# A change to a kernel

A Trainium2 kernel in raw Bass. Each change is traced through the code before it is run; then its result is given, and at the end why.

## The inputs

From the reference program:

~~~python
D_MODEL = 1024
BATCH = 1
SEQ = 256
DEPTH = 2
GRID_W = 64
CTX_LEN = 256
EPS = 1e-6
ROPE_THETA = 10000.0
Q_BLOCK = 128
FOURIER_WIDTH = D_MODEL // 4
FOURIER_GROUPS = 4
FOURIER_GROUP_DIM = FOURIER_WIDTH // FOURIER_GROUPS
DIFF_WIDTH = D_MODEL - FOURIER_WIDTH
DIFF_HEAD_DIM = 64
DIFF_V_DIM = 2 * DIFF_HEAD_DIM
DIFF_HEADS = DIFF_WIDTH // DIFF_V_DIM
IN_WIDTH_EVEN = 3 * DIFF_WIDTH + FOURIER_WIDTH
ATTN_SCALE = DIFF_HEAD_DIM ** -0.5
LAMBDA_STD = 0.1
CONV_WIDTH = 31
D_FF = -(-8 * D_MODEL // (3 * 256)) * 256
N_A_LAYERS = DEPTH // 2
N_B_LAYERS = DEPTH - N_A_LAYERS
D_RNN = D_MODEL
RG_HEADS = 4
RG_BLOCK = D_RNN // RG_HEADS
CONV_W = 4
RG_C = 8.0
HEAD_DIM = 128
N_HEADS = D_MODEL // HEAD_DIM
D_ATT = N_HEADS * HEAD_DIM
MOBA_BLOCK = 256
MOBA_TOPK = 3
Q_CHUNK = 16
NEG_INF = -1e30
_drawn_inputs = setup_inputs
def setup_inputs(seed=0):
    out = dict(first_inputs(seed))
    for name, value in second_inputs(seed + 1).items():
        if name != "x":
            out[name + "_2"] = value
    return out
def setup_inputs(seed=0):
    import zlib
    import numpy as np
    out = dict(_drawn_inputs(seed))
    spreads = {}
    factors = {'ev_lambda_q2': 8.0,
     'od_pw1_b': 8.0,
     'od_dw_b': 6.042,
     'od_ln_g': 3.55,
     'od_ln_b': 7.726,
     'od_pw2_b': 5.187,
     'norm_g_2': 5.685,
     'rg_conv_b_2': 7.574,
     'rg_b_a_2': 8.0,
     'rg_b_x_2': 8.0,
     'kv_norm_g_2': 8.0,
     'kv_mod_b_2': 8.0,
     'final_norm_g_2': 2.795}
    for name, (base, spread) in spreads.items():
        noise = np.random.default_rng([zlib.crc32(name.encode()), seed]).standard_normal(out[name].shape)
        drawn = base * np.exp(spread * noise) if base else spread * noise
        out[name] = jnp.asarray(drawn.astype(out[name].dtype))
    for name, factor in factors.items():
        out[name] = (out[name] * factor).astype(out[name].dtype)
    return out
~~~

## The kernel

This version passes the check below. Parts that the changes do not touch are left out, as marked.

~~~python
from contextlib import ExitStack
import concourse.bass as bass
from concourse import mybir
F32 = mybir.dt.float32
R32 = mybir.dt.float32r
BF16 = mybir.dt.bfloat16
ALU = mybir.AluOpType
ACT = mybir.ActivationFunctionType
AX_X = mybir.AxisListType.X
P = 128
D = 1024
KT = D // P
S = 256
# ... lines 14 to 22 left out
RG_CONV = 4
# ... lines 24 to 57 left out
ROW_GROUPS = [
    [("ada_b", 96), ("c", 8), ("c_ctx", 8), ("c_2", 8), ("final_g", 8)],
# ... lines 60 to 103 left out
def build(nc, t_in, out):
    with ExitStack() as ctx:
        sems = {}
        def sem(name):
            if name not in sems:
                sems[name] = ctx.enter_context(nc.semaphore(name))
            return sems[name]
# ... lines 111 to 120 left out
        job_sum = place("job_sum", [P, D], 112 * KB)
# ... lines 122 to 139 left out
        ones = small("ones", [P, P])
# ... lines 141 to 190 left out
        rot = place("rot", [P, 2, 512], S1)
# ... lines 192 to 226 left out
        RUP = S + RG_CONV - 1
        ru_pad = place("ru_pad", [P, KT, RUP], BIG)
        gT = place("gT", [P, KT, S], BIG + 9 * KB)
        rg_tok = place("rg_tok", [P, NT, 512], BIG + 17 * KB)
        uc = place("uc", [P, KT, S], BIG + 21 * KB)
        r_gate = place("r_gate", [P, KT, S], BIG + 29 * KB)
        i_gate = place("i_gate", [P, KT, S], BIG + 37 * KB)
        b_seq = place("b_seq", [P, KT, S], BIG)
        y_full = place("y_full", [P, KT, S], S1)
        rg_w = [place(f"rg_w{n}", [P, 4, 2, S], (96 + 8 * n) * KB) for n in range(2)]
        akT = place("akT", [P, KT, S], BIG)
        aqT = place("aqT", [P, KT, S], BIG + 8 * KB)
        av = place("av", [P, NT, D], BIG + 16 * KB)
        ag = place("ag", [P, NT, D], BIG + 24 * KB)
        a_tok = place("a_tok", [P, NT, 512], BIG + 32 * KB)
        ap_ = place("ap_", [P, 2, S], BIG + 36 * KB)
        apT = place("apT", [P, 2, NT, P], BIG + 38 * KB)
        ao = place("ao", [P, NT, D], BIG + 40 * KB)
        kv_full = place("kv_full", [P, KT, S], BIG + 40 * KB)
        last_gate = place("last_gate", [P, D], BIG)
        tmp = place("tmp", [P, 2, 512], BIG + 9 * KB)
        sq_half = place("sq_half", [P, 2, 512], BIG + 13 * KB)
        gate_dram = {name: nc.dram_tensor(f"gate_{name}", (1, D), F32, kind="Internal").ap()
# ... lines 250 to 255 stand in the diff
        s_step, s_sums, s_rows = sem("job_step"), sem("job_sums"), sem("job_rows")
        s_red, s_cols = sem("job_turned"), sem("job_cols")
        def kview(w, n=None):
            return w.rearrange("(k p) n -> p k n", p=P)
        def pc(name, k=0, n=1):
            return pcol[:, COL[name] + k:COL[name] + k + n]
        def mc(v, k=0, n=KT):
            return mcol[:, v * KT + k:v * KT + k + n]
        block = ctx.enter_context(nc.Block())
        @block.sync
        def _(sp):
            def load_unit(u, parts, i=None):
                n = u + ADA0
                if n >= N_LAND:
                    if n - N_LAND < ADA0:
                        sp.wait_ge(sem("ada0_used"), n - N_LAND + 1)
                    else:
                        sp.wait_ge(s_lo, at(n - N_LAND - ADA0 + 1, i, 6))
                slot = n % N_LAND
                for view, src in parts(w_land[slot]):
                    sp.dma_start(view, src).then_inc(landed[slot], 16)
            def cols_half(w, col, j):
                def parts(land):
# ... lines 279 to 347 left out
        def _(pool):
            pool.memset(silu_pad[:, :, :], 0.0).then_inc(sem("filled"), 1)
            pool.memset(ones[:, :], 1.0).then_inc(sem("filled"), 1)
# ... lines 351 to 368 left out
            def load_bias(q, src):
                for g in range(4):
                    pool.dma_start(row_bias[q][32 * g:32 * g + 32, :],
                                   src[:, 256 * g:256 * g + 256].broadcast_to([32, 256])).then_inc(sem("row_bias_in"), 16)
            def gate_rows(q):
                pool.wait_ge(sem("row_bias_in"), 64 * BIASES_IN[q])
                if q in (6, 12):
                    pool.wait_ge(sem("rows_kept"), 3 if q == 6 else 8)
                    rows = kept_rows[:, 512:768]
                else:
                    pool.wait_ge(s_rows, rows_upto(q))
                    rows = job_rows[:, :]
                pool.tensor_tensor(rows, rows, row_bias[q][:, :], ALU.add).then_inc(sem("gate_rows"), 1)
                store_rows(GATES[q], rows)
            def store_rows(name, rows):
                pool.wait_ge(sem("gate_rows"), SPREADS.index(name) + 1)
                for g in range(4):
                    pool.dma_start(gate_dram[name][0:1, 256 * g:256 * g + 256], rows[32 * g:32 * g + 1, :]).then_inc(sem("gate_out"), 16)
            def load_gate(name, dst):
                pool.wait_ge(sem("gate_out"), gate_stored("pw2b" if name == "pw2" else name))
                pool.dma_start(dst[:, :], gate_dram[name][0:1, :].broadcast_to([P, D])).then_inc(sem("gate_in"), 16)
            ada_b, mod_b = t_in["ada_b"], t_in["mod_b_2"]
            ada = [t_in["ada_w"][n] for n in range(2)]
            mod = [t_in["mod_w_2"][n] for n in range(2)]
            pow_half("n_x", NT)
            pow_half("n_ctx", NT)
            for q in range(3):
                load_job(q, ada[0], (q + 2) * D, range(2))
# ... lines 397 to 406 stand in the diff
            pow_half("sub", 12)
            pool.wait_ge(sem("four_ft"), 2)
            load_gate("out", gate)
            load_job(3, ada[0], 5 * D, range(2, 4))
            pool.wait_ge(sem("d_o"), 2 * HEADS)
            load_bias(3, ada_b[0:1, 5 * D:6 * D])
            load_bias(6, ada_b[1:2, 2 * D:3 * D])
            load_bias("pw2b", t_in["od_pw2_b"])
            def load_row(name, dst, landed_sem):
                src = t_in[name]
                if len(src.shape) == 1:
                    src = src.rearrange("(a n) -> a n", a=1)
                pool.dma_start(dst[:, :], src[0:1, :].broadcast_to([P, D])).then_inc(sem(landed_sem), 16)
            def zero_ffn():
                pool.memset(zeros[:, :], 0.0).then_inc(sem("zeros"), 1)
            pow_tiles("n_ffn0")
            load_job(4, ada[1], 0, range(2))
            zero_ffn()
            pool.wait_ge(*seen("lo", "sub", HEADS))
            pool.wait_ge(sem("four_y"), 1)
            pool.dma_start(taps[0:CONV, :], t_in["od_dw_w"][0]).then_inc(sem("conv_in"), 16)
            pool.dma_start(tap_waves[0:CONV, :], t_in["k_tap_waves"]).then_inc(sem("conv_in"), 16)
            pool.dma_start(few_waves[:, :, :], t_in["k_few_waves"].rearrange("(t p) n -> p t n", p=P)).then_inc(sem("conv_in"), 16)
            for h in range(2):
# ... lines 431 to 434 left out
            gate_rows(3)
# ... lines 436 to 440 left out
            gate_rows(6)
            pool.wait_ge(sem("gate_rows"), SPREADS.index("pw2") + 1)
            pool.tensor_tensor(kept_rows[:, 0:256], kept_rows[:, 512:768], row_bias["pw2b"][:, :], ALU.mult).then_inc(sem("gate_rows"), 1)
# ... lines 444 to 454 left out
            for n in range(2 * NT):
                t, cols = n // 2, slice(512 * (n % 2), 512 * (n % 2) + 512)
                pool.tensor_tensor(x[:, t, cols], x[:, t, cols], bias_rows[:, cols], ALU.add).then_inc(sem("x_bias"), 1)
# ... lines 458 to 463 left out
            load_bias(9, ada_b[1:2, 5 * D:6 * D])
            load_bias(12, mod_b[0:1, 2 * D:3 * D])
            load_bias(17, mod_b[1:2, 2 * D:3 * D])
            load_job(10, mod[0], 0, (2,))
            gate_rows(9)
# ... lines 469 to 476 left out
            gate_rows(12)
# ... lines 478 to 497 left out
            gate_rows(17)
# ... lines 499 to 504 left out
        def _(act):
# ... lines 506 to 513 left out
            def job_copy(q, i=None):
                act.wait_ge(s_sums, at(q + 1, i, 1))
                if q >= 4:
                    act.wait_ge(s_cols, at(cols_upto(q - 1), i, 1))
# ... lines 518 to 521 left out
                if i is not None:
                    act.activation(kept_rows[:, bass.ds(i * 256, 256)], COLS[:, 256:512], ACT.Copy).then_inc(sem("rows_kept"), 1)
                act.activation(job_rows[:, :], COLS[:, 256:512], ACT.Copy).then_inc(s_rows, 1)
# ... lines 525 to 549 left out
            def tile_hi(stage, full, hi, shift, banks, unit, residual_steps=None):
                def upper(t, k):
                    cols = slice(t * P, t * P + P)
                    act.wait_ge(*seen("tr", stage, KT * t + 8))
                    act.activation(full[:, k, cols], bank[banks[t][1]][:, P * (k - 4):P * (k - 4) + P], ACT.Identity,
                                   scale=a_col[:, k:k + 1], bias=mc(shift, k, 1)).then_inc(sem("act_full"), 1)
# ... lines 556 to 613 left out
            def turn_copy(dst, h0, nh, tok):
                n = turned[0]
                turned[0] += 1
                act.wait_ge(sem("turn"), n + 1)
                act.activation(dst[:, h0:h0 + nh, tok:tok + P],
# ... lines 619 to 628 left out
            for c in range(5):
# ... lines 630 to 656 left out
                        act.activation(k_ctx[:, t, :], bank[2 + t][:, :], ACT.Copy).then_inc(sem("in_act"), 1)
                if c == 3:
                    act.wait_ge(s_used, 8)
                    act.wait_ge(sem("turn"), 8)
                    for t in range(NT):
                        act.activation(k_ctx[:, t, 0:256], bank[2 + t][:, 0:256], ACT.Copy).then_inc(sem("in_act"), 1)
                        act.activation(v_tok[:, t, 0:256], bank[2 + t][:, 256:512], ACT.Copy).then_inc(sem("in_act"), 1)
            ITS = [(h, t) for h in range(HEADS) for t in range(NT)]
            def exps(n):
                for c in range(2):
# ... lines 667 to 669 left out
                    act.activation(prob[:, n % 2, c, :], bank[2 * (n % 2) + c][:, :], ACT.Exp, scale=0.125,
                                   bias=nb[:, n % 2, c:c + 1], accum_out=esum[:, n % 2, c:c + 1]).then_inc(sem("d_exp"), 1)
# ... lines 672 to 684 left out
                    act.activation(v_tok[:, (NT if src == 0 else 0) + t, 256:768], bank[6 + t][:, :], ACT.Copy).then_inc(sem("in_act"), 1)
# ... lines 686 to 750 left out
            def spectrum_out(c):
                act.wait_ge(sem("spec_mm"), c + 1)
                dst = spec[:, c, :] if c < 4 else few_spec[:, :]
                act.activation(dst, bank[6 + c % 2][:, :], ACT.Copy).then_inc(sem("spec_out"), 1)
# ... lines 755 to 774 left out
            act.activation(rln[:, :], bank[5][:, 0:S], ACT.Sqrt, scale=1.0 / D, bias=eps_col[:, 0:1]).then_inc(sem("ln_std"), 1)
            for k in range(KT):
                act.wait_ge(sem("ln_norm"), k + 1)
                act.activation(xfull[:, k, :], csq[:, k, :], ACT.Silu, scale=pc("od_ln_g", k),
                               bias=pc("od_ln_b", k)).then_inc(sem("full"), 1)
# ... lines 780 to 791 left out
            def rg_turned(c, func=ACT.Copy):
                act.wait_ge(sem("rg_in_turn"), c + 1)
                for g in range(2):
                    k = 4 * (c % 2) + 2 * g
                    dst = ru_pad[:, k:k + 2, RG_CONV - 1:RUP] if c < 2 else gT[:, k:k + 2, :]
                    act.activation(dst, bank[4 + g][:, :].rearrange("p (k s) -> p k s", k=2), func).then_inc(sem("rg_turned"), 1)
            def rg_sigmoids(g):
                n, h = RG_GROUPS[g]
                act.wait_ge(sem("rg_gates"), g + 1)
                for e in range(2):
                    k = 2 * h + e
                    src = bank[6 + g % 2][:, 256 * e:256 * e + 256]
                    if n == 0:
                        ins = act.activation(r_gate[:, k, :], src, ACT.Sigmoid, bias=pc("rg_b_a_2", k))
                    else:
                        ins = act.activation(i_gate[:, k, :], src, ACT.Tanh, scale=0.5, bias=half_bias[:, k:k + 1])
# ... lines 808 to 853 left out
            def copies(stage, c, dst):
# ... lines 855 to 860 left out
                for t in range(NT):
# ... lines 862 to 865 left out
                    else:
                        func = ACT.Copy if stage == "kv" else ACT.Silu
                        act.activation(dst[:, t, 512 * (c - 2):512 * (c - 2) + 512], bank[2 * (c % 2) + t][:, :],
                                       func).then_inc(sem(f"{stage}_rows"), 1)
            for stage, dst, turned_dst in (("kv", av, akT), ("att_in", ag, aqT)):
                if stage == "att_in":
                    full_hi("n_att", kv_full, xT_hi)
                for c in range(4 if stage == "kv" else 2):
                    copies(stage, c, dst)
# ... lines 875 to 883 left out
            def a_exp(n):
# ... lines 885 to 889 left out
                act.activation(ap_[:, n % 2, 0:keys], bank[2 + n % 2][:, 0:keys], ACT.Exp, scale=float(P) ** -0.5,
                               bias=nb[:, n % 2, 0:1], accum_out=esum[:, n % 2, 0:1]).then_inc(sem("a_exp"), 1)
            def gate_rows(c):
                act.wait_ge(s_used, base + 2 * c + 2)
                for t in range(NT):
                    act.activation(ag[:, t, 512 * (c - 2):512 * (c - 2) + 512], bank[t][:, :], ACT.Copy).then_inc(sem("att_in_rows"), 1)
            split_hi(base + 6)
            a_exp(0)
            for n, (h, t) in enumerate(A_ITS):
# ... lines 899 to 907 left out
                if n == 4:
                    gate_rows(2)
# ... lines 910 to 913 left out
                if n == 13:
                    gate_rows(3)
# ... lines 916 to 926 left out
        def _(dve):
# ... lines 928 to 938 left out
                                  w_hi[u % N_SPLIT][:, :].bitcast(F32), ALU.subtract).then_inc(s_lo, 1)
            def job_units(q, units, i=None):
                c = 0 if JOBS[q] < V_MOD0 else 2
                for j in units:
                    dve.wait_ge(a_landed[j % 2], at(16 * (2 * q + j // 2 + 1), i, 32))
                    for e in range(2):
                        n = 2 * j + e
                        w = a_land[j % 2][:, e * D:e * D + D]
                        if n == 0:
                            if q >= 1:
                                dve.wait_ge(s_sums, at(q, i, 1))
                            ins = dve.tensor_scalar(job_sum[:, :], w, silu_c[:, c, n:n + 1], None, ALU.mult)
                        else:
                            dve.wait_ge(s_step, at(8 * q + n, i, 8))
                            ins = dve.scalar_tensor_tensor(out=job_sum[:, :], in0=w, scalar=silu_c[:, c, n:n + 1],
                                                           in1=job_sum[:, :], op0=ALU.mult, op1=ALU.add)
                        ins.then_inc(s_step, 1)
            def job_cols(q, i=None):
                v = JOBS[q]
                dve.wait_ge(*((s_sums, q + 1) if q < 3 else (s_red, at(turned_upto(q), i, 1))))
                if i is None:
                    dst, bias = mcol[:, v * KT:v * KT + KT], pcol[:, v * KT + (32 if v >= V_MOD0 else 0):][:, 0:KT]
                else:
# ... lines 962 to 968 stand in the diff
                                  ALU.add).then_inc(s_cols, 1)
            def norm_stats(stage, src, dst, n=NT, width=D):
                dve.wait_ge(*seen("ss", stage, n))
                dve.tensor_scalar(ms[:, 0:n], ss[:, 0:n], 1.0 / width, EPS, ALU.mult, ALU.add).then_inc(sem("ms"), 1)
                dve.wait_ge(*seen("rstd", stage, 1))
                if dst is not None:
                    for t in range(NT):
                        dve.tensor_scalar(dst[:, t, :], src[:, t, :], rstd[:, t:t + 1], None, ALU.mult).then_inc(sem("xn"), 1)
            def mod_cols(g, v_scale):
                link(dve.scalar_tensor_tensor(out=a_col[:, :], in0=mc(v_scale), scalar=1.0, in1=g, op0=ALU.add, op1=ALU.mult))
            def full_lo(stage, full, hi, lo, banks, a, b, ks=range(KT), turns=2 * KT, whole=False):
                if whole:
                    dve.wait_ge(*seen("tr", stage, turns))
                def low(n):
                    dve.wait_ge(*seen("hi", stage, n + 1))
                    dve.tensor_tensor(lo[:, ks[n], :], full[:, ks[n], :], hi[:, ks[n], :].bitcast(F32),
                                      ALU.subtract).then_inc(sem("lo"), 1)
                for n, k in enumerate(ks):
                    if not whole and k % 2 == 0:
                        dve.wait_ge(*seen("tr", stage, 2 * k + 4))
                    src = banks[k // 2][:, 256 * (k % 2):256 * (k % 2) + 256]
                    if b is None:
                        ins = dve.tensor_scalar(full[:, k, :], src, a(k), None, ALU.mult)
                    else:
                        ins = dve.tensor_scalar(full[:, k, :], src, a(k), b(k), ALU.mult, ALU.add)
# ... lines 994 to 998 left out
            def residual(c, t, b, wait):
# ... lines 1000 to 1004 left out
                dve.tensor_tensor(x[:, t, cols], x[:, t, cols], part, ALU.add).then_inc(sem("xres"), 1)
            def tile_mean(stage, t, squares):
                dve.wait_ge(*seen("ss", stage, squares))
                mean_sq = ms[:, t:t + 1]
                if stage == "n_rg":
                    for c in range(2):
                        n = 2 * t + c
                        ins = dve.tensor_tensor_reduce(sq_half[:, n % 2, :], sq_half[:, n % 2, :], bias_gate[:, 512 * c:512 * c + 512],
                                                       1.0 / D, 0.0, ALU.mult, ALU.add, ss[:, 4 + n:5 + n])
# ... lines 1014 to 1016 left out
                    link(dve.tensor_tensor(ss[:, 8 + 2 * t:10 + 2 * t], halves[:, :, 2 * t], halves[:, :, 2 * t + 1], ALU.add))
                    link(dve.tensor_scalar(ms[:, 4 + t:5 + t], ss[:, 8 + 2 * t:9 + 2 * t], 1.0 / D, EPS, ALU.mult, ALU.add))
                    dve.scalar_tensor_tensor(out=mean_sq, in0=ms[:, 4 + t:5 + t], scalar=EPS, in1=ss[:, 9 + 2 * t:10 + 2 * t],
                                             op0=ALU.mult, op1=ALU.add).then_inc(sem("ms"), 1)
                else:
                    link(dve.tensor_tensor(mean_sq, ss[:, 2 * t:2 * t + 1], ss[:, 2 * t + 1:2 * t + 2], ALU.add))
                    dve.tensor_scalar(mean_sq, mean_sq, 1.0 / D, EPS, ALU.mult, ALU.add).then_inc(sem("ms"), 1)
# ... lines 1024 to 1032 left out
            def tile_operand(stage, full, hi, lo, shift, banks, between, unit, squares=2 * NT):
# ... lines 1034 to 1039 left out
                for n in range(NT * KT):
# ... lines 1041 to 1050 left out
                    if k < 4:
                        if k == 0:
                            dve.wait_ge(*seen("tr", stage, n + 4))
                        dve.tensor_scalar(full[:, k, t * P:t * P + P], bank[banks[t][0]][:, P * k:P * k + P],
                                          a_col[:, k:k + 1], mc(shift, k, 1), ALU.mult, ALU.add).then_inc(sem("full"), 1)
# ... lines 1056 to 1066 left out
            dve.tensor_tensor(ada_sel[:, :].rearrange("p (h c) -> p h c", h=2), by_group[:, 0, :, 0:2], by_group[:, 1, :, 0:2],
                              ALU.add).then_inc(sem("ada_sel"), 1)
# ... lines 1069 to 1075 left out
            for n, dst in enumerate((mcol[:, 0:2 * KT], mcol_ctx[:, :])):
                dve.tensor_tensor(dst.rearrange("p (v h b) -> p v h b", v=2, h=2), turned[:, :, :, :, n], bias0,
                                  ALU.add).then_inc(sem("ada0_cols"), 1)
            dve.wait_ge(sem("ada0_cols"), 2)
            mod_cols(pc("mix_norm_g", 0, KT), 1)
            link(dve.scalar_tensor_tensor(out=b_col[:, :], in0=mcol_ctx[:, KT:2 * KT], scalar=1.0,
                                          in1=pc("mix_norm_g", 0, KT), op0=ALU.add, op1=ALU.mult))
# ... lines 1083 to 1085 left out
            def lambda_dots():
                rows_turned(2, bank[3])
                dve.wait_ge(sem("consts_in"), 144)
                for n in range(2):
                    dve.tensor_tensor_reduce(lam_junk[:, n, :], lam_in[:, 2 * n, :], lam_in[:, 2 * n + 1, :], 1.0, 0.0,
                                             ALU.mult, ALU.add, lam_tmp[:, n:n + 1]).then_inc(sem("lam_dot"), 1)
# ... lines 1092 to 1094 left out
                dve.scalar_tensor_tensor(out=sp_c[:, 0, :], in0=sp_c[:, 2, :], scalar=2.0, in1=lam,
                                         op0=ALU.mult, op1=ALU.add).then_inc(sem("sp_abs"), 1)
            def softplus_lambda():
                dve.wait_ge(sem("lam_exp"), 1)
                link(dve.tensor_tensor(lam_tmp[:, 4:5], lam_tmp[:, 3:4], lam_tmp[:, 2:3], ALU.subtract))
                link(dve.tensor_scalar(lam_tmp[:, 5:6], lam_tmp[:, 4:5], -(1.0 - SUB_SCALE), None, ALU.add))
                dve.wait_ge(sem("sp_exp"), 1)
                link(dve.tensor_scalar(sp_c[:, 3, :], sp_c[:, 1, :], 2.0, None, ALU.add))
# ... lines 1103 to 1105 left out
                link(dve.tensor_scalar(sp_c[:, 5, :], sp_c[:, 4, :], 1.0 / 17, 1.0 / 15, ALU.mult, ALU.add))
                for n in range(13, 0, -2):
                    link(dve.tensor_tensor(sp_c[:, 5, :], sp_c[:, 5, :], sp_c[:, 4, :], ALU.mult))
                    link(dve.tensor_scalar(sp_c[:, 5, :], sp_c[:, 5, :], 1.0 / n, None, ALU.add))
                link(dve.tensor_tensor(sp_c[:, 5, :], sp_c[:, 5, :], sp_c[:, 3, :], ALU.mult))
                link(dve.scalar_tensor_tensor(out=sp_c[:, 5, :], in0=sp_c[:, 5, :], scalar=2.0, in1=sp_c[:, 2, :],
                                              op0=ALU.mult, op1=ALU.add))
# ... lines 1113 to 1124 left out
            def rotate(src, t, n):
# ... lines 1126 to 1130 left out
                o4 = rot[:, t, 0:n].rearrange("p (m h d) -> p m h d", m=m, h=2)
                for dst, which in ((rope_cos, 0), (rope_sin, 1)):
                    ins = dve.tensor_tensor(dst[:, 0:n].rearrange("p (m d) -> p m d", d=32), v2,
                                            rope[:, t, which, :].unsqueeze(1).broadcast_to([P, 2 * m, 32]), ALU.mult)
                    link(ins)
                dve.tensor_tensor(o4[:, :, 0, :], c4[:, :, 0, :], s4[:, :, 1, :], ALU.subtract).then_inc(sem("rot"), 1)
                dve.tensor_tensor(o4[:, :, 1, :], s4[:, :, 0, :], c4[:, :, 1, :], ALU.add).then_inc(sem("rot"), 1)
            plan = [((s_used, 2), 0, 512, 0), ((s_used, 4), 2, 256, 2), ((sem("in_lat"), 1), 0, 512, 4),
                    ((sem("in_lat"), 2), 0, 256, 8)]
            def take(c):
                event, b, n, free = plan[c]
                dve.wait_ge(*event)
                if free:
                    dve.wait_ge(sem("turn"), free)
                for t in range(NT):
                    if c or t:
                        dve.wait_ge(sem("rot"), 4 * c + 2 * t)
                    rotate(bank[b + t], t, n)
                    if c == 1:
                        dve.tensor_copy(f_tok[:, t, :], bank[b + t][:, 256:512]).then_inc(sem("f_tok"), 1)
                    if c == 3:
                        dve.tensor_copy(v_tok[:, NT + t, 0:256], bank[b + t][:, 256:512]).then_inc(sem("v_lat"), 1)
            split_lo(2)
            norm_stats("n_ctx", ctx_x, ctx_x)
            split_lo(3)
            lambda_dots()
            take(0)
            split_lo(4)
            full_lo("n_ctx", ctx_full, ctxT_hi, ctxT_lo, bank[4:8], lambda k: b_col[:, k:k + 1],
                    lambda k: mcol_ctx[:, k:k + 1], whole=True)
            split_lo(5)
            take(1)
            job_units(0, range(1))
            split_lo(6)
            take(2)
            job_units(0, (1,))
            split_lo(7)
            job_units(0, (2,))
            split_lo(8)
            job_units(0, (3,))
            job_units(1, (0, 1))
# ... lines 1172 to 1186 stand in the diff
                link(dve.reciprocal(rsum[:, b, :], esum[:, b, :]))
                link(dve.tensor_scalar(rsum[:, b, 1:2], rsum[:, b, 1:2], esum[:, b, 0:1], lam_tmp[:, 5:6], ALU.mult, ALU.mult))
                if n >= 2:
                    dve.wait_ge(sem("d_turn"), n - 1)
                dve.scalar_tensor_tensor(out=diff[:, b, :], in0=prob[:, b, 1, :], scalar=rsum[:, b, 1:2],
# ... lines 1192 to 1202 stand in the diff
                o = o_tok[:, t, :].rearrange("p (h e) -> p h e", h=HEADS)
                dve.tensor_tensor(o, o, rstd[:, t * HEADS:t * HEADS + HEADS].unsqueeze(2).broadcast_to([P, HEADS, P]),
                                  ALU.mult).then_inc(sem("xn"), 1)
            link(dve.tensor_scalar(a_col[:, 0:1], pc("ev_subln_g"), SUB_SCALE, None, ALU.mult))
            full_lo("sub", o_full, xT_hi, xT_lo, bank[2:5], lambda k: a_col[:, 0:1], None, range(HEADS), 12)
            dve.wait_ge(sem("four_hi"), 2)
            for f in range(2):
                dve.tensor_tensor(xT_lo[:, HEADS + f, :], bank[6][:, 256 * f:256 * f + 256],
                                  xT_hi[:, HEADS + f, :].bitcast(F32), ALU.subtract).then_inc(sem("four_lo"), 1)
            dve.wait_ge(s_cols, cols_upto(2))
            def dense_residual(stage, after):
                split_lo(BASE[stage] + 2)
                split_lo(BASE[stage] + 3)
                if stage == "out":
                    job_units(3, (0, 1))
                if stage == "pw2":
                    job_units(9, (2, 3))
                dve.wait_ge(sem("gate_in"), gate_landed(stage))
                if stage == "pw2":
                    dve.wait_ge(sem("x_bias"), 2 * NT)
                residual(0, 0, 0, seen("part", stage, 1))
                residual(0, 1, 1, (s_used, BASE[stage] + 2))
                split_lo(BASE[stage] + 4)
                if stage == "out":
                    job_units(3, (2,))
# ... lines 1228 to 1234 left out
            def ffn(layer, loops, first_job, left):
# ... lines 1236 to 1247 left out
                if layer == 0:
                    job_units(3, (3,))
# ... lines 1250 to 1252 left out
                job_units(first_job, range(2))
                done = 0
                for q, n in loops:
                    with dve.Fori(0, n) as i:
                        for b in range(2):
# ... lines 1258 to 1262 left out
                            if b == 0:
                                job_units(q, (2,), i)
                                split_lo(u + 4, i)
                                hidden_lo(c, i)
                                job_units(q, (3,), i)
                            else:
                                split_lo(u + 4, i)
                                job_units(q + 1, (0,), i)
                                hidden_lo(c, i)
                                job_cols(q, i)
                                job_units(q + 1, (1,), i)
# ... lines 1274 to 1294 left out
            def glu(c):
# ... lines 1296 to 1298 left out
                for t in range(NT):
                    dve.tensor_tensor(ag_tok[:, t, :], bank[2 * (c % 2) + t][:, :], pw1_bias[:, c, :], ALU.add).then_inc(sem("pw1_ag"), 1)
# ... lines 1301 to 1304 left out
            def times_taps(c):
# ... lines 1306 to 1316 left out
                dve.scalar_tensor_tensor(out=z_re[:, cols], in0=prod[:, 256:512], scalar=-1.0, in1=prod[:, 0:256], op0=ALU.mult,
                                         op1=ALU.add, accum_out=z_sum[:, 2 * c:2 * c + 1]).then_inc(sem("conv_z"), 1)
                dve.wait_ge(sem("conv_prod"), 3 * c + 3)
                dve.scalar_tensor_tensor(out=z_im[:, cols], in0=cross[:, 0:256], scalar=1.0, in1=cross[:, 256:512], op0=ALU.mult,
                                         op1=ALU.add, accum_out=z_sum[:, 2 * c + 1:2 * c + 2]).then_inc(sem("conv_z"), 1)
                if c >= 1:
                    dve.wait_ge(sem("conv_z"), 2 * c + 2)
                    before = z_sum[:, 0:2] if c == 1 else z_sum[:, 8:10]
                    link(dve.tensor_tensor(z_sum[:, 8:10], before, z_sum[:, 2 * c:2 * c + 2], ALU.add))
            def few_times_taps(n, rows, after):
# ... lines 1327 to 1330 left out
                dve.scalar_tensor_tensor(out=few_z[rows, :], in0=prod[rows, 0:256], scalar=1.0, in1=prod[rows, 256:512], op0=ALU.mult,
                                         op1=ALU.add, accum_out=z_sum[rows, 10:11]).then_inc(sem("conv_few_z"), 1)
# ... lines 1333 to 1340 left out
            for n in (4, 2, 1):
                link(dve.tensor_tensor(sums[:, 0:n], sums[:, 0:n], sums[:, n:2 * n], ALU.add))
# ... lines 1343 to 1366 left out
            for k in range(KT):
                dve.wait_ge(sem("conv_mm"), 2 * (k // 2) + 2)
                dve.scalar_tensor_tensor(out=conv[:, k, :], in0=bank[(6, 0, 1, 2)[k // 2]][:, 256 * (k % 2):256 * (k % 2) + 256],
                                         scalar=dw_bias[:, k:k + 1], in1=mean[:, :], op0=ALU.add,
# ... lines 1371 to 1387 left out
            def rg_scan(k):
                dve.wait_ge(sem("rg_b"), k + 1)
                dve.tensor_tensor_scan(uc[:, k, :], r_gate[:, k, :], i_gate[:, k, :], 0.0, ALU.mult,
                                       ALU.add).then_inc(sem("rg_h"), 1)
            for c in range(2):
                if c == 1:
                    split_lo(base + 4)
                job_units(15, (2 + c,))
                split_lo(base + 2 * c + 3)
                if c == 1:
                    job_cols(15)
                dve.wait_ge(sem("rg_turned"), 2 * c + 2)
                for tap in range(RG_CONV):
                    w = COL["rg_conv_w_2"] + tap * KT
                    for e in range(4):
                        k = 4 * c + e
                        src = ru_pad[:, k, tap:tap + S]
                        if tap == 0:
                            ins = dve.tensor_scalar(uc[:, k, :], src, pcol[:, w + k:w + k + 1], pc("rg_conv_b_2", k),
                                                    ALU.mult, ALU.add)
                        else:
                            dve.wait_ge(sem("rg_conv"), 4 * (RG_CONV * c + tap - 1) + e + 1)
                            ins = dve.scalar_tensor_tensor(out=uc[:, k, :], in0=src, scalar=pcol[:, w + k:w + k + 1],
                                                           in1=uc[:, k, :], op0=ALU.mult, op1=ALU.add)
# ... lines 1412 to 1419 left out
            for k in range(KT):
                dve.wait_ge(sem("rg_a2"), k + 1)
                dve.scalar_tensor_tensor(out=b_seq[:, k, :], in0=y_full[:, k, :], scalar=1.0, in1=b_seq[:, k, :],
                                         op0=ALU.add, op1=ALU.mult).then_inc(sem("rg_m"), 1)
            for k in range(KT):
                dve.wait_ge(sem("rg_sig"), rg_sigs(1, k))
                dve.scalar_tensor_tensor(out=i_gate[:, k, :], in0=i_gate[:, k, :], scalar=1.0, in1=uc[:, k, :],
                                         op0=ALU.add, op1=ALU.mult).then_inc(sem("rg_iu"), 1)
# ... lines 1428 to 1456 left out
            for stage in ("kv", "att_in"):
                if stage == "att_in":
                    job_cols(16)
                    dve.wait_ge(s_cols, cols_upto(16))
# ... lines 1461 to 1464 left out
                for c in range(4 if stage == "kv" else 2):
                    if c > 0 or stage == "att_in":
                        split_lo(BASE[stage] + 2 * c + 2)
                    if stage == "kv" and c == 3:
                        job_units(17, (2,))
                    split_lo(BASE[stage] + 2 * c + 3)
                    if stage == "kv" and c < 3:
                        job_units(16 + c // 2, [(0, 1), (2, 3)][c % 2])
                    elif stage == "att_in" and c == 0:
                        job_units(17, (3,))
# ... lines 1475 to 1522 left out
        def _(pe):
            def three(dst, hi, lo, whi, wlo, start, stop):
                pe.matmul(dst, hi, whi, start=start, stop=False)
                pe.matmul(dst, hi, wlo, start=False, stop=False)
                return pe.matmul(dst, lo, whi, start=False, stop=stop)
# ... lines 1528 to 1549 left out
                    for t in range(NT):
                        pe.transpose(banks[k // 2][:, 256 * (k % 2) + t * P:256 * (k % 2) + t * P + P],
                                     src[:, t, k * P:k * P + P], ident[:, :]).then_inc(sem("tr"), 1)
            def turn_tile(stage, t, banks):
                pe.wait_ge(*seen("xn", stage, t + 1))
                for k in range(KT):
                    pe.transpose(bank[banks[t][k // 4]][:, P * (k % 4):P * (k % 4) + P],
                                 xn[:, t, k * P:k * P + P], ident[:, :]).then_inc(sem("tr"), 1)
            def first_chunk(stage, u, banks, turned=False):
                if not turned:
                    turn_tile(stage, 0, banks)
                for j in range(2):
                    unit_wait(u + j)
                    half(u + j, j, xT_hi, xT_lo, bank[0:2], None, stage, (0,))
                turn_tile(stage, 1, banks)
                for j in range(2):
                    half(u + j, j, xT_hi, xT_lo, bank[0:2], s_used, stage, (1,))
            def gate_mid(stage):
                def mid():
                    if stage == "rg_out":
                        pe.wait_ge(sem("rg_turned"), 8)
                    if stage == "out":
                        pe.wait_ge(sem("four_lo"), 2)
                return mid
# ... lines 1574 to 1581 stand in the diff
                if q >= 1:
                    pe.wait_ge(s_cols, at(cols_upto(q - 1), i, 1))
                    pe.wait_ge(s_rows, at(rows_upto(q - 1), i, 1))
                for g in range(4):
                    ins = pe.matmul(COLS[32 * g:32 * g + 32, 256:512], ones[:, 0:32], job_sum[:, 256 * g:256 * g + 256],
                                    start=True, stop=True)
                ins.then_inc(s_sums, 1)
            def job_turn(q, i=None):
                pe.wait_ge(s_rows, at(rows_upto(q), i, 1))
                for b in range(2):
                    ins = pe.transpose(COLS[:, P * b:P * b + P], job_rows[:, P * b:P * b + P], ident[:, :])
                ins.then_inc(s_red, 1)
            pe.wait_ge(sem("ident_in"), 16)
            pe.wait_ge(sem("filled"), 3)
            def turn_rows(g, dst):
                pe.wait_ge(sem(f"prow{g}"), 16 * len(ROW_GROUPS[g]))
                n = sum(k for _, k in ROW_GROUPS[g])
                pe.transpose(dst[:, 0:n], prow[0:n, g, :], ident[0:n, 0:n]).then_inc(sem("prow_tr"), 1)
            turn_rows(0, bank[4])
            def ada0_sums(v):
                for b in range(4):
                    pe.matmul(bank[2][:, 16 * v + 4 * b:16 * v + 4 * b + 4], ada_rows[:, v, b * P:b * P + P], ada_sel[:, :],
                              start=True, stop=True).then_inc(sem("ada0_tr"), 1)
            pe.wait_ge(sem("silu_pad"), 1)
# ... lines 1606 to 1623 left out
            def turn_heads(c):
                nh = 4 if c % 2 == 0 else 2
                rot_need = {0: 4, 1: 8, 2: 12, 3: 16}[c]
                for src in range(1 if c < 2 else 2):
                    for t in range(NT):
                        n = turned[0]
                        turned[0] += 1
                        if src == 0:
                            pe.wait_ge(sem("rot"), rot_need - 2 * (1 - t))
                        else:
                            pe.wait_ge(sem("in_act"), {2: t + 1, 3: 2 + 2 * t + 1}[c])
                        if n >= 2:
                            pe.wait_ge(sem("turn_out"), n - 1)
                        buf = rot if src == 0 else k_ctx
                        for h in range(nh):
                            ins = pe.transpose(bank[(4, 6 if n < 8 else 5)[n % 2]][:, h * P:h * P + P], buf[:, t, h * P:h * P + P], ident[:, :])
                        ins.then_inc(sem("turn"), 1)
            turned = [0]
            bank_read = [[("ada0_rows", 2)], [("cols_in", 3)], [("rot", 4)], [("rot", 8), ("f_tok", 2)], [("rot", 12)],
                         [("in_act", 2)], [("rot", 16), ("v_lat", 2)], [("in_act", 6)]]
# ... lines 1644 to 1688 left out
                    pe.wait_ge(sem("turn_out"), 12)
                elif n == 5:
                    pe.wait_ge(sem("d_o"), 4)
                else:
                    pe.wait_ge(sem("d_diffT"), n if n < 5 else n - 1)
                for k in range(4):
                    ins = pe.transpose(bank[turn_bank(n)][:, k * P:k * P + P], diff[:, n % 2, k * P:k * P + P], ident[:, :])
                ins.then_inc(sem("d_turn"), 1)
            def diff_v(n):
                h, t = ITS[n]
                pe.wait_ge(sem("d_diffT"), n + 1)
                if n == 0:
                    pe.wait_ge(sem("turn_out"), 12)
                elif n in (4, 5):
                    pe.wait_ge(sem("in_act"), 10)
                else:
                    pe.wait_ge(sem("d_o"), n if n < 4 else n - 1)
                for k in range(4):
                    ins = pe.matmul(bank[o_bank(n)][:, 0:P], diffT[:, n % 2, k, :], v_tok[:, k, h * P:h * P + P],
                                    start=k == 0, stop=k == 3)
                ins.then_inc(sem("d_pv"), 1)
            def late_value_products(src, j, ts=range(NT)):
                u = 8 + j
                unit_wait(u)
# ... lines 1713 to 1723 stand in the diff
            turn_heads(3)
            late_value_products(1, 1).then_inc(sem("in_ctx"), 1)
            for n in range(len(ITS)):
# ... lines 1727 to 1733 stand in the diff
                if n == 0:
                    pe.wait_ge(sem("in_act"), 8)
                if n < 4:
# ... lines 1737 to 1742 stand in the diff
            pe.wait_ge(sem("f_tok"), 2)
            pe.wait_ge(sem("d_exp"), 2 * len(ITS))
            for f in range(2):
                for t in range(NT):
                    ins = pe.matmul(bank[f][:, :], f_tok[:, t, f * P:f * P + P], dft[:, t, :], start=t == 0, stop=t == NT - 1)
                ins.then_inc(sem("four_ft"), 1)
            pe.wait_ge(sem("d_o"), len(ITS))
            pe.wait_ge(*seen("xn", "sub", NT))
            for h in range(HEADS):
                for t in range(NT):
                    pe.transpose(bank[2 + h // 2][:, 256 * (h % 2) + t * P:256 * (h % 2) + t * P + P],
                                 o_tok[:, t, h * P:h * P + P], ident[:, :]).then_inc(sem("tr"), 1)
            pe.wait_ge(sem("four_fts"), 2)
            for f in range(2):
                for n in range(2):
                    ins = pe.matmul(bank[6][:, 256 * f:256 * f + 256], four_g[:, n, f, :],
                                    ftT[:, f, 256 * n:256 * n + 256], start=n == 0, stop=n == 1)
            ins.then_inc(sem("four_y"), 1)
            def dense(stage, n_chunks, ready=None, after=None, before=None, parts=True, job=(), turn_banks=None,
                      norm_after=None, mid=None, within=None):
                for c in range(n_chunks):
                    if before is not None:
                        before(c)
# ... lines 1766 to 1864 left out
            def spectrum(c):
                if c == 0:
                    pe.wait_ge(sem("conv_in"), 176)
                if c == 1:
                    pe.wait_ge(s_cols, cols_upto(8))
# ... lines 1870 to 1901 left out
            def from_waves(c):
# ... lines 1903 to 1909 left out
                for e in range(2):
                    if (c, e) == (3, 1):
                        for n in range(3):
                            pe.wait_ge(sem("ln_mean_waves"), n + 1)
                            ins = pe.matmul(bank[4][:, 0:S], ones[:, :], mean_waves[:, n, :], start=n == 0, stop=n == 2)
                        ins.then_inc(sem("ln_mean_mm"), 1)
                    dst = bank[(6, 0, 1, 2)[c]][:, 256 * e:256 * e + 256]
                    cols = slice(256 * c + P * e, 256 * c + P * e + P)
                    pe.matmul(dst, z_re[:, cols], back[:, 0, :], start=True, stop=False)
                    pe.matmul(dst, z_im[:, cols], back[:, 1, :], start=False, stop=False)
                    pe.matmul(dst, few_z[r, P * e:P * e + P], back[r, 2, :], start=False, stop=True).then_inc(sem("conv_mm"), 1)
# ... lines 1921 to 1929 left out
            def pw1_after(c):
                if c == 0:
# ... lines 1932 to 1934 left out
                    pe.matmul(bank[7][:, 0:KT], ones[:, :], pc("od_dw_b", 0, KT), start=True, stop=True).then_inc(sem("dw_bias_mm"), 1)
# ... lines 1936 to 1948 left out
            for k in range(KT):
                pe.wait_ge(sem("ln_sq"), k + 1)
                ins = pe.matmul(bank[5][:, 0:S], ones[:, :], csq[:, k, :], start=k == 0, stop=k == KT - 1)
# ... lines 1952 to 1968 left out
            for c in range(4):
# ... lines 1970 to 1985 left out
                if c == 1:
                    job_turn(15)
                    pe.wait_ge(s_cols, cols_upto(15))
# ... lines 1989 to 2067 left out
            pe.wait_ge(s_rows, rows_upto(17))
# ... lines 2069 to 2137 left out
~~~

## The check

Each version is built for the chip and then run in the instruction-level simulator with its race detector on. The run must end, and the outputs must be finite and agree with the reference within bounds. A version can fail by a data race, a semaphore race, a deadlock, NaN or inf, wrong values, a read of memory that it has not written, or a refusal by the build. The simulator fills memory that was never written with NaN and refuses most reads of bytes that still belong to an earlier tile. The race detector takes semaphore waits and drains, with what follows from them, as order. Queue order serves between TensorE's matmuls and transposes, except in the row-tile case below; on another engine it does not order a compute instruction's write after an earlier compute instruction's read, whatever the distance. It also counts as data races, when nothing orders them, two engines on one PSUM bank and 32-partition quadrant, reads included; two matmuls from different row tiles of one tiling mode into one bank and quadrant; and two Pool instructions in which different Q7 cores both read or both write the same 16 partitions, the cores being counted from each operand's start partition. A wait on an engine's compute instruction covers its earlier compute instructions. Most reads of SBUF or PSUM bytes last written under another tensor's name are refused, padding included.

## Change 1, to the kernel above

~~~diff
--- before.py
+++ after.py
@@ -250,6 +250,7 @@
                      for name in (*GATES.values(), "pw2b")}
         bank = [ctx.enter_context(nc.psum_tensor(f"bank{i}", [P, 512], F32)) for i in range(8)]
         COLS = bank[7]
+        JOB_COLS = {1: bank[1], 2: COLS}
         landed = [sem(f"w_landed{i}") for i in range(N_LAND)]
         a_landed = [sem(f"a_landed{i}") for i in range(N_ALAND)]
         s_hi, s_lo, s_used = sem("w_hi"), sem("w_lo"), sem("w_used")
@@ -397,10 +398,10 @@
                 if q == 2:
                     pool.wait_ge(sem("rot"), 16)
                     pool.dma_start(dft[:, :, :], t_in["k_dft"].rearrange("(t p) n -> p t n", p=P)).then_inc(sem("dft_in"), 16)
-                    pool.wait_ge(sem("turn"), 12)
-                    load_bias(0, ada_b[0:1, 2 * D:3 * D])
-                    gate_rows(0)
                 load_job(q, ada[0], (q + 2) * D, range(2, 4))
+            pool.wait_ge(sem("turn"), 12)
+            load_bias(0, ada_b[0:1, 2 * D:3 * D])
+            gate_rows(0)
             load_job(3, ada[0], 5 * D, range(2))
             pool.wait_ge(sem("rot"), 16)
             pool.dma_start(mask[:, :], t_in["k_mask"]).then_inc(sem("mask_in"), 16)
@@ -962,7 +963,7 @@
                     dst = mcol[:, bass.ds(i * KT + v * KT, KT)]
                     bias = pcol[:, bass.ds(i * KT + (v * KT + (32 if v >= V_MOD0 else 0)), KT)]
                 if q < 3:
-                    dve.tensor_tensor(dst, COLS[:, 0:KT], bias, ALU.add).then_inc(s_cols, 1)
+                    dve.tensor_tensor(dst, JOB_COLS[q][:, 0:KT], bias, ALU.add).then_inc(s_cols, 1)
                     return
                 turned = COLS[:, 0:256].rearrange("p (b g r) -> p g b r", b=2, g=4)[:, :, :, 0]
                 dve.tensor_tensor(dst.rearrange("p (g b) -> p g b", g=4), turned, bias.rearrange("p (g b) -> p g b", g=4),
@@ -1172,15 +1173,16 @@
             take(3)
             job_units(1, (2, 3))
             split_lo(9)
+            job_cols(1)
             softplus_lambda()
-            job_cols(1)
+            job_units(2, (0,))
             row_max(0)
             for n, (h, t) in enumerate(ITS):
                 b = n % 2
                 if n + 1 < len(ITS):
                     row_max(n + 1)
                 if n == 0:
-                    job_units(2, (0, 1))
+                    job_units(2, (1, 2))
                 dve.wait_ge(sem("d_exp"), 2 * n + 2)
                 if n >= 2:
                     dve.wait_ge(sem("d_o"), n - 1)
@@ -1192,11 +1194,11 @@
                                          in1=prob[:, b, 0, :], op0=ALU.mult, op1=ALU.add).then_inc(sem("d_diff"), 1)
                 if n == 0:
                     split_lo(10)
-                if n in (1, 2):
-                    job_units(2, (n + 1,))
+                if n == 1:
+                    job_units(2, (3,))
                 if n == 3:
                     split_lo(11)
-                if n == 5:
+                if n == 6:
                     job_cols(2)
             norm_stats("sub", None, None, 12, P)
             for t in range(NT):
@@ -1574,8 +1576,11 @@
             def job_reduce(q):
                 pe.wait_ge(s_step, 8 * q + 8)
                 pe.wait_ge(*((s_rows, 1) if q == 1 else (s_cols, cols_upto(q - 1))))
+                if q == 1:
+                    pe.wait_ge(sem("rot"), 16)
+                    pe.wait_ge(sem("v_lat"), 2)
                 for k in range(KT):
-                    ins = pe.matmul(COLS[:, k:k + 1], job_sum[:, k * P:k * P + P], ones[:, 0:1], start=True, stop=True)
+                    ins = pe.matmul(JOB_COLS[q][:, k:k + 1], job_sum[:, k * P:k * P + P], ones[:, 0:1], start=True, stop=True)
                 ins.then_inc(s_sums, 1)
             def job_sums(q, i=None):
                 pe.wait_ge(s_step, at(8 * q + 8, i, 8))
@@ -1713,11 +1718,10 @@
                 hi, lo = (xT_hi, xT_lo) if src == 0 else (ctxT_hi, ctxT_lo)
                 return half(u, j, hi, lo, bank[6:8], s_used if src == 0 and 1 in ts else None, None, ts)
             pe.wait_ge(sem("turn_out"), 8)
+            pe.wait_ge(s_rows, 1)
             job_reduce(1)
+            late_value_products(1, 0)
             pe.wait_ge(s_cols, cols_upto(1))
-            late_value_products(1, 0)
-            pe.wait_ge(sem("rot"), 16)
-            pe.wait_ge(sem("v_lat"), 2)
             scores(0)
             pe.wait_ge(sem("in_act"), 6)
             scores(1)
@@ -1727,7 +1731,7 @@
                 if n + 2 < len(ITS):
                     scores(n + 2)
                 turn_diff(n)
-                if n == 6:
+                if n == 7:
                     pe.wait_ge(s_cols, cols_upto(2))
                 if n >= 1:
                     diff_v(n - 1)
@@ -1737,6 +1741,7 @@
                     late_value_products(0, n // 2, (n % 2,))
                 if n == 4:
                     pe.wait_ge(sem("in_act"), 10)
+                if n == 5:
                     job_reduce(2)
             diff_v(len(ITS) - 1)
             pe.wait_ge(sem("dft_in"), 16)
~~~

### Trace

1. The diff, hunk by hunk.
   - `JOB_COLS = {1: bank[1], 2: COLS}`: the column sums of job 1 go to bank 1, and those of job 2 stay in bank 7.
   - Pool: the `turn` 12 wait, `load_bias(0)` and `gate_rows(0)` move behind `load_job(2, ..., range(2, 4))`.
   - DVE `job_cols`: reads `JOB_COLS[q][:, 0:KT]`.
   - DVE prologue: `job_cols(1)` goes before `softplus_lambda()`, and `job_units(2, (0,))` is added before `row_max(0)`.
   - DVE loop: units 1 and 2 run at n = 0, unit 3 at n = 1, and `job_cols(2)` moves from n == 5 to n == 6.
   - PE `job_reduce`: new waits on `rot` 16 and `v_lat` 2 for q = 1, and a new destination bank.
   - PE prologue: a `s_rows` 1 wait is added, `late_value_products(1, 0)` goes before the `s_cols` wait, and the `rot`/`v_lat` waits are removed there.
   - PE loop: the `s_cols` wait for job 2 moves from n == 6 to n == 7, and `job_reduce(2)` from n == 4 to n == 5.

2. Is bank 1 free when `job_reduce(1)` writes columns 0 to 7? `take(3)` uses `bank[b + t]` with b = 0, so it reads banks 0 and 1. It ends with `rot` at 16 and `v_lat` at 2, and `job_reduce(1)` now waits on both. The next writer of bank 1 is `scores(0)`, whose banks 0 and 1 follow from `bank[2 * (n % 2) + c]` in `exps`. It stands after `pe.wait_ge(s_cols, cols_upto(1))`, which the DVE read raises. The operand is a PSUM output with one column per matmul, as before. Closed by that wait.

3. Is bank 7 free for `late_value_products(1, 0)`, now ahead of the `s_cols` wait? It writes `bank[6:8]`. Job 0's rows are in `COLS[:, 256:512]`, and the ACT copy of them increments `s_rows`; the new `s_rows` 1 wait covers that copy. Job 1's columns are no longer in bank 7. Closed.

4. Can the DVE prologue block? `job_cols(1)` waits for `s_sums` 2, from `job_reduce(1)`. That needs `s_step` 16 (from `job_units(1, (2, 3))`), `rot` 16 and `v_lat` 2 (from `take(3)`), all earlier on DVE. It also needs `turn_out` 8 and `s_rows` 1 from ACT. `softplus_lambda` waits for `lam_exp` and `sp_exp`, whose DVE inputs come from `lambda_dots`, earlier still. The ACT lines for these are left out; no printed line makes a cycle. Then `job_units(2, (0,))` waits for `s_sums` 2 before overwriting `job_sum`, which job 1's matmuls read. Closed by that wait.

5. Does Pool's new order feed job 2? Units 0 and 1 come from `range(2)`. Unit 2 reuses landing slot 0 after DVE's unit 0, now issued before the loop. Unit 3 reuses slot 1 after unit 1, at n = 0. So DVE's wait for unit 2 at n = 0 and for unit 3 at n = 1 can both be met without `gate_rows(0)`. Pool's later `turn` 12 comes from `turn_heads(3)`, which does not need job 2. The slot waits inside `load_job` are left out. No cycle appears.

6. Which banks do the loop's `diff_v` calls use? `o_bank` is left out, but its waits show much. For n < 4 `diff_v(n)` waits for `d_o` n, so one bank is reused. `diff_v(4)` and `diff_v(5)` wait instead for `in_act` 10, which completes the copies from `bank[6 + t]`, banks 6 and 7. `diff_v(6)` waits for `d_o` 5, reuse of `o_bank(4)`. So n = 4 and n = 5 take banks 6 and 7, one each.

7. Which of them takes 7? In the passing code `job_reduce(2)` wrote bank 7 at trip 4, and `diff_v(4)` ran at trip 5, before the `s_cols` wait at trip 6. Had `o_bank(4)` been 7, it would have overwritten the sums unprotected. So `o_bank(4)` is 6 and `o_bank(5)` is 7, and the wait at n == 6 stood directly before `diff_v(5)`.

8. Run the new PE loop. Trip 5: `scores(7)`, `turn_diff(5)`, `diff_v(4)` into bank 6, then `job_reduce(2)` into bank 7 columns 0 to 7. Trip 6: `scores(8)`, `turn_diff(6)`, no `s_cols` wait, then `diff_v(5)` writes `bank[7][:, 0:P]`, over those eight columns. Trip 7: only here comes the wait for `cols_upto(2)`, after the overwrite.

9. Does another wait place DVE's read before `diff_v(5)`? `diff_v(5)` waits for `d_diffT` 6 and `in_act` 10. `d_diffT` 6 follows DVE's diff of n = 5. The read, `dve.tensor_tensor(dst, JOB_COLS[q][:, 0:KT], bias, ALU.add)`, is now at DVE n == 6, after the diff of n = 6, so that chain does not cover it. In the other direction, DVE at n = 6 waits for `d_exp` 14, `d_o` 5, `d_turn` 5 and `s_sums` 3. None is an increment of `diff_v(5)`, whose `d_pv` is the sixth. The two accesses are unordered on the same bytes of bank 7. The Trainium skill's PSUM page also says a TensorE write and a VectorE read on one bank and quadrant collide. The consumer that evacuates `diff_v(5)` may meet the DVE read in that bank too.

10. Could it hang before the race? PE at trip 7 waits for DVE's n = 6, which needs `row_max(7)` from `scores(7)` at PE trip 5, and `d_exp` 14; both are available. No deadlock.

11. The bank 1 move and the Pool reordering hold. The shifted wait leaves `diff_v(5)` free to write bank 7 against `job_cols(2)`. Overwritten column sums would also give wrong values, but the race detector meets the unordered pair first. The remaining doubt is the unseen `o_bank`. The forecast is a data race.

Verdict before the run: it fails with a data race (chance of passing: 6 in 100).

### Result

The version failed with a data race.

~~~text
PsumBankConflict: PSUM bank conflict (core 0): PE WRITE(bank7) and the earlier DVE READ(bank7) both use PSUM bank 7, partitions 0-31, and nothing orders them: the earlier instruction is DVE instruction #195 and engine PE is only synchronized with DVE instructions through #194.
Prior Instruction I-2752 : DVE TensorTensor wait:S[job_sums]>=3 out=[dt.float32@mcol_73_set+32:[[160, 128], [1, 8]]] in=[dt.float32@bank7_set:[[512, 128], [1, 8]], dt.float32@pcol_72_set+32:[[384, 128], [1, 8]]] op=AluOpType.add  update:S[job_cols]++1
Current Instruction I-4998 :  PE Matmult wait:S[in_act]>=10 out=[dt.float32@bank7_set:[[512, 128], [1, 128]]] in=[dt.float32@v_tok_120_set+256:[[3072, 128], [1, 128]], dt.float32@diffT_128_set+512:[[1024, 128], [1, 128]]] start_tensor_calc=True stop_tensor_calc=False tile_size=(128, 128) tile_position=(0, 0) 
~~~

## Trying a fix

Step 8 found it: `diff_v(5)`, the PE Matmult into bank7 that waits `in_act` 10, precedes the wait under `if n == 7:`. DVE #195, waiting `job_sums` 3, is `job_cols(2)`; PE is synchronized only through #194. The wait belongs at trip 6, before `diff_v(5)`.

~~~diff
--- before.py
+++ after.py
@@ -1732,5 +1732,5 @@
                     scores(n + 2)
                 turn_diff(n)
-                if n == 7:
+                if n == 6:
                     pe.wait_ge(s_cols, cols_upto(2))
                 if n >= 1:
~~~

At trip 6 the `s_cols` wait again stands directly before `diff_v(5)`, so bank 7 is read first. The new risk is a cycle: DVE's n = 6 needs `scores(7)`, `d_o` 5, `d_turn` 5 and `s_sums` 3, all issued by PE through trip 5, so none appears. PE's `turn_diff(6)` stands before the wait and likely uses another bank. Faults later in the kernel remain a small doubt. Chance of passing: 90 in 100.

The patched version passed the check.

The run confirms that the wait at trip 6 closes the race and that nothing later fails the check; it was not run on a chip. The patch cures the fault and gives up only the one-trip delay of PE's wait. The forecast's "all issued by PE" is false for `d_o` 5: PE issues `diff_v(4)`, but the count follows the evacuation of its result. That `turn_diff(6)` uses another bank was a guess at left-out lines.

## Why change 1 failed

Where one engine has read a PSUM bank and quadrant, another engine may write there only when it is ordered after that read. Before the change `pe.wait_ge(s_cols, cols_upto(2))` stood at n == 6, directly before `diff_v(5)`, and so protected the column sums.

A chip would be harmed if the two overlap: the Trainium skill's PSUM page says a TensorE write and a VectorE read on one bank and quadrant raise `PSUM_COLLISION` and spoil the read. An earlier matmul would overwrite the sums.

The trace in hindsight. The forecast before the change was run was right. Steps 7 to 9 decided it. Step 7 inferred `o_bank(5)` = 7 from waits, since `o_bank` is left out; the message confirms it. Step 6 is false in "For n < 4 `diff_v(n)` waits for `d_o` n": n = 0 waits for `turn_out` 12, and `d_o` n holds for n = 1 to 3. Step 9 passes over `turn_diff(6)`, which PE issues before `diff_v(5)`; its wait for `d_diffT` 5 is printed, but its wait for DVE's diff is left out, and that wait is likely what brings PE's knowledge of DVE to one instruction short of the read. Steps 4 and 5 rested partly on left-out ACT and Pool lines; the patched version keeps those parts and passes, which settles them for the simulator. It also keeps `job_reduce(2)` at trip 5 and `job_cols(2)` at n == 6, so the later trips of these two were not at fault.

To carry over. When a wait that releases a shared PSUM bank moves to a later loop trip, list each write to the bank, in the quadrants that were read, between the old and the new place, and check that another wait reaches the last read itself and not merely the instruction before it.
